# A change to a kernel

A Trainium2 kernel in Tile for eight cores. Each change is traced through the code before it is run; then its result is given, and at the end why.

## The inputs

From the reference program:

~~~python
D_MODEL = 1024
BATCH = 1
SEQ = 1024
DEPTH = 1
EPS = 1e-6
SSM_WIDTH = 512
SSM_GROUP = 16
SSM_GROUPS = SSM_WIDTH // SSM_GROUP
SSM_STATE = 64
DT_MIN = 1e-3
DT_MAX = 1e-1
NSA_HEADS = 8
NSA_KV_HEADS = 2
GQA_RATIO = NSA_HEADS // NSA_KV_HEADS
HEAD_DIM = 64
NSA_WIDTH = NSA_HEADS * HEAD_DIM
KV_WIDTH = NSA_KV_HEADS * HEAD_DIM
CMP_LEN = 32
CMP_STRIDE = 16
CMP_HIDDEN = 256
SLC_LEN = 64
N_SEL = 16
N_LOCAL = 2
WINDOW = 512
Q_BLOCK = 128
BIG = 1e4
REL_BUCKETS = 32
REL_MAX_DIST = 128
D_FF = -(-8 * D_MODEL // (3 * 256)) * 256
IN_SIZES = [SSM_WIDTH, NSA_WIDTH] + [KV_WIDTH] * 6 + [3 * NSA_HEADS, 2 * D_MODEL]
IN_COLS = sum(IN_SIZES)
IN_SPLITS = [int(v) for v in np.cumsum(IN_SIZES)[:-1]]
kernel_name = "hybrid_s5_nsa_gated_block"
~~~

The reference program's inputs, by name, type and shape, before any split over the cores:

~~~text
x: bfloat16 [1, 1024, 1024]
norm_mix_g: bfloat16 [1, 1024]
w_in: bfloat16 [1, 1024, 3864]
ssm_a_re: bfloat16 [1, 32, 64]
ssm_a_im: bfloat16 [1, 32, 64]
ssm_log_dt: bfloat16 [1, 32]
ssm_b_re: bfloat16 [1, 32, 64, 16]
ssm_b_im: bfloat16 [1, 32, 64, 16]
ssm_c_re: bfloat16 [1, 32, 16, 64]
ssm_c_im: bfloat16 [1, 32, 16, 64]
ssm_d: bfloat16 [1, 512]
ssm_w_glu: bfloat16 [1, 512, 512]
w_up_ssm: bfloat16 [1, 512, 1024]
cmp_pos_k: bfloat16 [1, 32, 64]
cmp_pos_v: bfloat16 [1, 32, 64]
cmp_w1_k: bfloat16 [1, 2048, 256]
cmp_w2_k: bfloat16 [1, 256, 64]
cmp_w1_v: bfloat16 [1, 2048, 256]
cmp_w2_v: bfloat16 [1, 256, 64]
rel_bias: bfloat16 [32, 8]
w_up_nsa: bfloat16 [1, 512, 1024]
w_out: bfloat16 [1, 1024, 1024]
norm_ffn_g: bfloat16 [1, 1024]
w_ffn_gate: bfloat16 [1, 1024, 2816]
w_ffn_up: bfloat16 [1, 1024, 2816]
w_ffn_down: bfloat16 [1, 2816, 1024]
norm_final_g: bfloat16 [1024]
~~~

## The kernel

This version passes the check below. Parts that the changes do not touch are left out, as marked.

~~~python
import math
import numpy as np
import ml_dtypes
import concourse.bass as bass
from concourse import mybir, replica_groups
from concourse.replica_groups import PhysicalAddress
BF = mybir.dt.bfloat16
F32 = mybir.dt.float32
AF = mybir.ActivationFunctionType
OP = mybir.AluOpType
AX = mybir.AxisListType
NEG = -1e30
TWO_PI = 2.0 * math.pi
MAGIC = 12582912.0
EPS = 1e-6
GROUPS = [list(range(8))]
SBUF_BYTES = 207 * 1024
S5_BYTES = 52 * 1024
def input_shard_spec():
    a = ("core_a", "core_b", "hbm")
    return {
        "x": (None, a, None),
# ... lines 23 to 37 left out
def _bucket(d):
    n = np.maximum(d, 0)
    nf = np.maximum(n, 1).astype(np.float32)
    large = 16 + (np.log(nf / np.float32(16)) / np.float32(math.log(128 / 16)) * np.float32(16)).astype(np.int32)
    large = np.minimum(large, 31)
    return np.where(n < 16, n, large)
def _onehot(d):
    oh = np.zeros((33, d.size), np.float32)
    b = _bucket(d)
    ok = d >= 0
    oh[b[ok], np.nonzero(ok)[0]] += 1.0
    oh[31, ok] -= 1.0
    oh[32, ~ok] = 1.0
    return oh
def _bf(a):
    return np.ascontiguousarray(a).astype(ml_dtypes.bfloat16)
def kernel(tc, ins, outs):
    nc = tc.nc
    V, S, P, T, D = nc.vector, nc.scalar, nc.gpsimd, nc.tensor, nc.sync
# ... lines 57 to 66 left out
    c_sel[32, np.arange(184) - 56 > 7] = 1.0
    cst = np.concatenate([c_id, c_j, c_h4, c_mask, c_ad, c_sel], axis=1)
    c_w = np.zeros((128, 4, 240), np.float32)
    for g in range(4):
        for c in range(16):
            c_w[16 * g + c, g, 112 + c] = 1.0
    oh = np.concatenate([_onehot(np.arange(368) - 143), _onehot(255 - np.arange(384))], axis=1)
    d_cst = nc.inline_tensor(_bf(cst), name="c_cst")
    d_w = nc.inline_tensor(_bf(c_w.reshape(128, 960)), name="c_wsel")
# ... lines 76 to 83 left out
    with (
        tc.sbuf_pool(name="all", bufs=1) as kp,
        tc.tile_pool(name="dram", bufs=1, space=bass.MemoryType.DRAM) as dp,
        tc.psum_pool(name="psb", bufs=2) as pb,
        tc.psum_pool(name="pss", bufs=4) as pss,
    ):
        def big(nm, dt=F32):
            return pb.tile([128, 1024 if dt == F32 else 2048], dt, name=nm, tag="big")
        def sm(nm, dt=F32):
            return pss.tile([128, 512 if dt == F32 else 1024], dt, name=nm, tag="sm")
        plan = {"phase": 0.0, "s5": 0.0}
        arenas = {"main": (0, SBUF_BYTES - S5_BYTES, []), "s5": (SBUF_BYTES - S5_BYTES, SBUF_BYTES, [])}
        def room(shape, dt, arena="main"):
            lo_, hi_, tiles = arenas[arena]
            n = int(np.prod(shape[1:])) * (4 if dt == F32 else 2)
            n = (n + 31) // 32 * 32
            at = lo_
            for lo, hi in sorted((o, o + s_) for o, s_, e_ in tiles if e_ >= plan["s5" if arena == "s5" else "phase"]) + [(hi_, hi_)]:
                if lo - at >= n:
                    return at, n
                at = max(at, hi)
            return None, n
        def sb(shape, dt, nm, end=9, arena="main"):
            off, n = room(shape, dt, arena)
            assert off is not None, (nm, n, plan["phase"])
            arenas[arena][2].append((off, n, end))
            return kp.tile(shape, dt, name=nm, offset=off, tag="at_" + nm, bufs=1)
        def phase(p):
            plan["phase"] = p
# ... lines 113 to 120 left out
        with tc.collective(replica_groups=GROUPS, shared_outs=[t_[:] for t_ in (kk, vv, qq, uq, hg, z, oall)], sems=7) as cc:
            sems = list(cc.sems)
            def exchange(dst, src, **pattern):
                sem = sems.pop(0)
                inc = cc.remote_dma_broadcast_einops(dst, src, remote_sem=sem, **pattern)
                cc.wait_inc(sem, inc, acquire=[dst])
            def a2a(dst, src, pattern):
                exchange(dst, src, rearrange=pattern)
# ... lines 129 to 131 left out
            def bulk(out, in_, depth=2, after=None):
                d_ = D.dma_start(out=out, in_=in_)
                if after is not None:
                    tc.add_manual_dep(d_.ins, after.ins.name, mybir.DependencyInfo(mybir.DependencyClass.Sync, mybir.DependencyReason.DATA), reason="bulk start")
                if len(chain) >= depth:
                    tc.add_manual_dep(d_.ins, chain[-depth].ins.name, mybir.DependencyInfo(mybir.DependencyClass.Sync, mybir.DependencyReason.DATA), reason="bulk chain")
                chain.append(d_)
# ... lines 139 to 150 left out
            CC = sb([64, 256], BF, "CC", 3.9)
# ... lines 152 to 155 left out
            def load_kv(k):
                D.dma_start(out=wkv[:, k:k + 2], in_=wr[:, k:k + 2, 1024:1816])
# ... lines 158 to 199 left out
            def spin(n):
                pz = big("spin")
                for _ in range(n):
                    T.matmul(pz[:, 0:512], zero[:, 0:128], zero[:], start=True, stop=True)
            spin(6)
            hid = sb([128, 128], BF, "hid")
            mhalf = sb([128, 1], F32, "mhalf")
            V.memset(mhalf[:], -0.5)
            warm = sb([128, 1], F32, "warm")
            S.activation(warm[:], mhalf[:], AF.Exp)
            hpi = sb([128, 1], F32, "hpi", 4, arena="s5")
            V.memset(hpi[:], 0.5 * math.pi)
# ... lines 212 to 226 left out
            def rstd_of(src, nm, junk):
                ss = sb([128, 1], F32, "ss_" + nm)
                S.activation(junk, src, AF.Square, accum_out=ss[:])
                ms = sb([128, 1], F32, "ms_" + nm)
                V.tensor_scalar(ms[:], ss[:], 1.0 / 1024, EPS, OP.mult, OP.add)
                r = sb([128, 1], F32, "r_" + nm)
                P.tensor_tensor(r[:], ms[:], mhalf[:], OP.pow)
                return r
            wgr = ins["w_ffn_gate"][0].rearrange("(p k) n -> p k n", k=8)
            wur = ins["w_ffn_up"][0].rearrange("(p k) n -> p k n", k=8)
            wdr = ins["w_ffn_down"][0].rearrange("(m p) n -> p m n", p=128)
            wgu, wdt = [], []
            def load_gu(c, after=None, e0=0, ne=2):
                w_ = 384 if c < 3 else 256
                if e0 == 0:
                    wgu.append(sb([128, 2, 8, w_], BF, "wgu%d" % c, 9, arena="s5"))
                for e in range(e0, ne):
                    bulk(wgu[c][:, e], (wgr, wur)[e][:, :, 384 * c:384 * c + w_], after=after)
                    after = None
            def load_d(c):
                n = 4 if c < 2 else 3
                t_ = sb([128, n, 1024], BF, "wd%d" % c, 9, arena="s5" if c == 0 else "main")
                wdt.append(t_)
                for e in range(0, n, 2):
                    f = min(e + 2, n)
                    bulk(t_[:, e:f], wdr[:, 4 * c + e:4 * c + f])
            def sf(shape, nm, dt=F32):
                return sb(shape, dt, nm, 4, arena="s5")
            s5v = {}
            def s5_setup():
                are, aim = lam[:, 0:4], lam[:, 4:8]
                sh3 = [128, 4, 16]
                def rnd(dst, src, E=V):
                    k_ = sf(list(dst.shape), "rk%d" % rnd.n)
                    rnd.n += 1
                    E.tensor_scalar(k_[:], src, MAGIC, None, OP.add)
                    E.tensor_scalar(k_[:], k_[:], MAGIC, None, OP.subtract)
                    E.tensor_tensor(dst, src, k_[:], OP.subtract)
# ... lines 265 to 272 left out
                th = sf([128, 4], "th")
                S.activation(th[:], xx[:], AF.Tanh, scale=0.5)
                yield
                f8 = sf([128, 4], "f8")
# ... lines 277 to 296 left out
                s1 = sf([128, 8], "s1")
                S.activation(sn[:, 0], ang[:, 0], AF.Sin, scale=TWO_PI)
                S.activation(sn[:, 1], ang[:, 1], AF.Sin, scale=-TWO_PI, bias=hpi[:])
                S.activation(s1[:], yr[:], AF.Sin, scale=TWO_PI)
                den = sf([128, 4], "den")
                t4 = sf([128, 4], "t4")
# ... lines 303 to 308 left out
                R_ = sf(sh3, "R_", BF)
                I_ = sf(sh3, "I_", BF)
                V.tensor_tensor(R_[:], mg[:], sn[:, 1].rearrange("p (g n) -> p g n", g=4), OP.mult)
                V.tensor_tensor(I_[:], mg[:], sn[:, 0].rearrange("p (g n) -> p g n", g=4), OP.mult)
                yield
                cpl = {E: [sf([128, 1024 if E is P else 512], "cpl%d%d" % (n, b), BF) for b in range(2)] for n, E in enumerate((V, P))}
                def cplx(nm, i0, n, a_, b_2, op, E):
                    o = sf([128, 4, n, 16], nm, BF)
                    sh = [128, 4, n, 16]
                    u1, u2 = (c_[:, 0:64 * n].rearrange("p (g n c) -> p g n c", g=4, n=n) for c_ in cpl[E])
                    E.tensor_tensor(u1, R_[:, :, i0:i0 + n].unsqueeze(3).to_broadcast(sh), a_[:].unsqueeze(2).to_broadcast(sh), OP.mult)
                    E.tensor_tensor(u2, I_[:, :, i0:i0 + n].unsqueeze(3).to_broadcast(sh), b_2[:].unsqueeze(2).to_broadcast(sh), OP.mult)
                    E.tensor_tensor(o[:], u1, u2, op)
                    return o
                CB = cplx("CB", 8, 8, Cb, Ca, OP.subtract, P)
# ... lines 324 to 330 left out
                tjs = sf([128, 2, 512], "tjs")
                S.activation(tjs[:, 0], angj[:, 0], AF.Sin, scale=TWO_PI)
                S.activation(tjs[:, 1], angj[:, 1], AF.Sin, scale=-TWO_PI, bias=hpi[:])
                sinT, cosT = tjs[:, 0], tjs[:, 1]
                yield
# ... lines 336 to 366 left out
                V.tensor_tensor(bs[:], tb[0][:], tb[1][:], OP.add)
                V.tensor_tensor(bx[:], tb[2][:], tb[3][:], OP.subtract)
                yield
                PBx = cplx("PBx", 7, 8, bx, bs, OP.subtract, P)
                yield
                CA = cplx("CA", 0, 16, Ca, Cb, OP.add, P)
                yield
                PB = cplx("PB", 7, 8, bs, bx, OP.add, V)
                yield
                psp = sm("ps_pt", BF)
                PT = sf([128, 8, 128], "PT", BF)
                for g in range(4):
                    T.transpose(psp[:, 128 * g:128 * g + 128], PB[:, g].rearrange("p n c -> p (n c)"), ident)
                for g in range(4):
                    T.transpose(psp[:, 512 + 128 * g:512 + 128 * g + 128], PBx[:, g].rearrange("p n c -> p (n c)"), ident)
                S.copy(PT[:].rearrange("p a b -> p (a b)"), psp[:])
                dv32 = sf([128, 4], "dv32")
                V.tensor_copy(dv32[:], dvec[:])
                dg = sf([128, 4, 128], "dg", BF)
                for g in range(4):
                    V.tensor_scalar(dg[:, g], ident, dv32[:, g:g + 1], None, OP.mult)
                rho = sf([128, 4, 128], "rho")
                P.tensor_copy(rho[:], mg[:, :, 15:16].to_broadcast([128, 4, 128]))
                P.memset(rho[:, :, 0:1], 0.0)
                s5v.update(rho=rho)
                s5v.update(PT=PT, CA=CA, CB=CB, cosT=cosT, sinT=sinT)
                yield
                psm = sm("ps_m")
                for g in range(4):
                    o = psm[:, 128 * g:128 * g + 128]
                    T.matmul(o, dg[:, g], adm, start=True, stop=False)
                    T.matmul(o, PB[:, g].rearrange("p n c -> p (n c)"), CA[:, g, 0:8].rearrange("p n c -> p (n c)"), start=False, stop=True)
                MT = sf([128, 4, 128], "MT", BF)
                V.tensor_tensor(MT[:], psm[:].rearrange("p (g m) -> p g m", g=4), mask.unsqueeze(1).to_broadcast([128, 4, 128]), OP.mult)
                s5v.update(MT=MT, rho=rho)
                yield
            def s5_run():
                uqf = uq[:].rearrange("p r t -> p (r t)")
                uqs = uqf.rearrange("p (j s) -> p s j", s=8)
                psU = sm("ps_U")
                for g in range(4):
                    for b in range(8):
                        T.matmul(psU[:, 128 * g:128 * g + 128], wselt[:, g, 112 - 16 * b:240 - 16 * b], uqs[:, 7 - b],
                                 start=(b == 0), stop=(b == 7))
                U = sf([128, 4, 128], "U", BF)
                S.copy(U[:].rearrange("p g j -> p (g j)"), psU[:])
                yield
                PT, CA, CB, cosT, sinT = (s5v[n] for n in ("PT", "CA", "CB", "cosT", "sinT"))
                psX0 = sm("ps_X0")
                psX1 = sm("ps_X1")
                for g in range(4):
                    T.matmul(psX0[:, 128 * g:128 * g + 128], PT[:, g], U[:, g], start=True, stop=True)
                for g in range(4):
                    T.matmul(psX1[:, 128 * g:128 * g + 128], PT[:, 4 + g], U[:, g], start=True, stop=True)
                W1 = sf([128, 512], "W1")
                W2 = sf([128, 512], "W2")
                V.tensor_tensor(W1[:], cosT, psX0[:], OP.mult)
                V.tensor_tensor(W2[:], sinT, psX1[:], OP.mult)
                P.tensor_tensor(W1[:], W1[:], W2[:], OP.subtract)
                yield
                G = sf([128, 512], "G")
                V.tensor_tensor_scan(G[:], s5v["rho"][:].rearrange("p g j -> p (g j)"), W1[:], 0.0, OP.mult, OP.add)
                Gv = G[:].rearrange("p (g j) -> p g j", g=4)
                P.tensor_tensor(Gc[:, :, 1:129], Gv, cosT.rearrange("p (g j) -> p g j", g=4), OP.mult)
                P.tensor_tensor(Gs[:, :, 1:129], Gv, sinT.rearrange("p (g j) -> p g j", g=4), OP.mult)
                yield
                psY = sm("ps_Y")
                for g in range(4):
                    o = psY[:, 128 * g:128 * g + 128]
                    T.matmul(o, U[:, g], s5v["MT"][:, g], start=True, stop=False)
                    T.matmul(o, Gc[:, g, 0:128], CA[:, g, 8:16].rearrange("p n c -> p (n c)"), start=False, stop=False)
                    T.matmul(o, Gs[:, g, 0:128], CB[:, g].rearrange("p n c -> p (n c)"), start=False, stop=True)
                y32 = W2
                S.copy(y32[:], psY[:])
                yield
                y2 = W1
                P.tensor_tensor(y2[:], y32[:], y32[:], OP.mult)
                P.tensor_scalar(y2[:], y2[:], 0.044715, 1.0, OP.mult, OP.add)
                P.tensor_tensor(y2[:], y2[:], y32[:], OP.mult)
                yield
                S.activation(y2[:], y2[:], AF.Tanh, scale=math.sqrt(2.0 / math.pi))
                V.tensor_scalar(y32[:], y32[:], 0.5, None, OP.mult)
                yield
                zsend = sb([128, 8, 64], BF, "zsend", 4, arena="s5")
                for g in range(4):
                    z_last = V.scalar_tensor_tensor(zsend[:, :, 16 * g:16 * g + 16], y2[:, 128 * g:128 * g + 128].rearrange("p (t c) -> p t c", t=8), 1.0,
                                           y32[:, 128 * g:128 * g + 128].rearrange("p (t c) -> p t c", t=8), OP.add, OP.mult)
                a2a(z[:], zsend[:], "R (S j) t f -> S (j t) R f")
                plan["s5"] = 4.5
                load_gu(0, after=z_last)
                load_gu(1, ne=1)
            setup = s5_setup()
            def step(n, gen=setup):
                for _ in range(n):
                    next(gen, None)
            xn = sb([128, 1024], BF, "xn")
            xv = x[:].rearrange("t (p k) -> t k p", k=8)
            gmb = gmix[:].unsqueeze(2).to_broadcast([128, 8, 128])
            psx = sm("ps_xT", BF)
            psv = psx[:].rearrange("p (k t) -> p k t", k=8)
            for k in range(8):
                T.transpose(psv[:, k], xv[:, k], ident)
            ss1 = sb([128, 1], F32, "ss1")
            prod = sb([128, 8, 128], F32, "prod", 0)
            hhi = sb([128, 8, 128], BF, "hhi", 4)
            hlo = sb([128, 8, 128], BF, "hlo", 0)
            for hh in range(2):
                sl = slice(4 * hh, 4 * hh + 4)
                V.tensor_tensor(prod[:, sl], psv[:, sl], gmb[:, sl], OP.mult)
                S.copy(hhi[:, sl], prod[:, sl])
            S.activation(xn[:], x[:], AF.Square, accum_out=ss1[:])
            for hh in range(2):
                sl = slice(4 * hh, 4 * hh + 4)
                V.tensor_tensor(hlo[:, sl], prod[:, sl], hhi[:, sl], OP.subtract)
            ms1 = sb([128, 1], F32, "ms1")
            V.tensor_scalar(ms1[:], ss1[:], 1.0 / 1024, EPS, OP.mult, OP.add)
            r1 = sb([128, 1], F32, "r1")
            P.tensor_tensor(r1[:], ms1[:], mhalf[:], OP.pow)
            wselt = sb([64, 4, 240], BF, "wselt", 4)
            w1bd = sb([128, 32, 128], BF, "w1bd", 2)
            P.memset(w1bd[0:64, :, 64:128], 0.0)
            P.memset(w1bd[64:128, :, 0:64], 0.0)
            r8 = sb([128, 1], F32, "r8")
            spin(1)
            psa = sm("ps_a", BF)
            T.transpose(psa[:, 0:4], A4[:, 0:128], ident[0:4, 0:4])
            T.transpose(psa[:, 4:8], A4[:, 128:256], ident[0:4, 0:4])
            T.transpose(psa[:, 64:128], CC[:, 0:128], ident[0:64, 0:64])
            T.transpose(psa[:, 128:192], CC[:, 128:256], ident[0:64, 0:64])
            lam = sb([128, 8], F32, "lam", 4, arena="s5")
            V.tensor_copy(lam[:], psa[:, 0:8])
            Ca = sb([128, 4, 16], BF, "Ca", 4, arena="s5")
            Cb = sb([128, 4, 16], BF, "Cb", 4, arena="s5")
            V.tensor_copy(Ca[:].rearrange("p g c -> p (g c)"), psa[:, 64:128])
            V.tensor_scalar(Ca[64:128].rearrange("p g c -> p (g c)"), psa[64:128, 64:128], -1.0, None, OP.mult)
            V.tensor_scalar(Cb[:].rearrange("p g c -> p (g c)"), psa[:, 128:192], -1.0, None, OP.mult)
            step(2)
            spin(2)
            pkv1 = sm("ps_kv1")
            pkv2 = sm("ps_kv2")
            for k in range(8):
                T.matmul(pkv1[:, 0:512], hhi[:, k], wkv[:, k, 0:512], start=(k == 0), stop=False, skip_group_check=True)
                T.matmul(pkv2[:, 0:280], hhi[:, k], wkv[:, k, 512:792], start=(k == 0), stop=False, skip_group_check=True)
                T.matmul(pkv1[:, 256:384], hlo[:, k], wkv[:, k, 256:384], start=False, stop=(k == 7), skip_group_check=True)
                T.matmul(pkv2[:, 0:128], hlo[:, k], wkv[:, k, 512:640], start=False, stop=(k == 7), skip_group_check=True)
            psr = big("ps_tab")
            kx = [sb([128, 2, 128], BF, "kx%d" % t, 0) for t in range(3)]
            S.activation(kx[2][:].rearrange("p g (t c) -> p t g c", t=2), pkv1[:, 0:256].rearrange("p (t g c) -> p t g c", t=2, g=2), AF.Copy, scale=r1[:])
            for t, pp, o_ in ((1, pkv2, 0), (0, pkv1, 256)):
                src = pp[:, o_:o_ + 128].rearrange("p (g c) -> p g c", g=2)
                V.tensor_scalar(kx[t][:, :, 0:64], src, r1[:], None, OP.mult)
                V.scalar_tensor_tensor(kx[t][:, :, 64:128], src, r1[:], kx[t][:, :, 0:64], OP.mult, OP.subtract)
            step(2)
            pq = sm("ps_q")
            def q_mm(ks):
                for k in ks:
                    for hl in range(2):
                        T.matmul(pq[:], (hhi, hlo)[hl][:, k], wq[:, k], start=(hl == 0 and k == 0), stop=(hl == 1 and k == 7))
            q_mm(range(4))
            ksend = sb([128, 8, 3, 128], BF, "ksend", 0)
            for g in range(2):
                psk = big("ps_kt%d" % g, BF) if g == 0 else sm("ps_kt%d" % g, BF)
                for t in range(3):
                    T.transpose(psk[:, 128 * t:128 * t + 128], kx[t][:, g], ident)
                ksv = ksend[:, 4 * g:4 * g + 4].rearrange("p r t f -> p r (t f)")
                e_ = V.tensor_copy if g == 0 else S.copy
                e_(ksv, psk[:, 0:384].unsqueeze(1).to_broadcast([128, 4, 384]))
            T.matmul(psr[0:1, 0:368], tab[:], oht[:, 0:368], start=True, stop=True)
            T.matmul(psr[0:1, 512:896], tab[:], oht[:, 368:752], start=True, stop=True)
            rows = sb([1, 752], BF, "rows", 0)
            V.tensor_copy(rows[:, 0:368], psr[0:1, 0:368])
            V.tensor_copy(rows[:, 368:752], psr[0:1, 512:896])
            a2a(kk[:], ksend[:], "R p S t f -> S p R t f")
            step(1)
            q_mm(range(4, 8))
            drow = dp.tile([1, 752], BF, name="drow")
            D.dma_start(out=drow[:], in_=rows[:])
            hk = sb([128, 256], BF, "hk", 4)
            dra = drow[:]
            D.dma_start(out=hk[:], in_=bass.AP(dra.tensor, dra.offset + 368, [[1, 128], [1, 256]]))
            D.dma_start(out=fz[0:16, :], in_=bass.AP(dra.tensor, dra.offset, [[16, 16], [1, 128]]))
            vsend = sb([128, 8, 131], BF, "vsend", 0)
            for t, pp, o_ in ((0, pkv1, 384), (1, pkv2, 128)):
                src = pp[:, o_:o_ + 128].rearrange("p (g c) -> p g c", g=2).unsqueeze(2).to_broadcast([128, 2, 4, 64])
                dst = vsend[:, :, 64 * t:64 * t + 64].rearrange("p (g r) c -> p g r c", g=2)
                if t == 0:
                    V.tensor_scalar(dst, src, r1[:], None, OP.mult)
                else:
                    S.activation(dst, src, AF.Copy, scale=r1[:])
            V.tensor_scalar(vsend[:, :, 128:131], pkv2[:, 256:280].rearrange("p (s c) -> p s c", s=8), r1[:], None, OP.mult)
            V.tensor_scalar(r8[:], r1[:], 0.125, None, OP.mult)
# ... lines 558 to 561 left out
            def u_mm(ks):
                for k in ks:
                    T.matmul(pu[:], hhi[:, k], wu_[:, k], start=(k == 0), stop=(k == 7))
            V.tensor_scalar(qx[:, :, 0], pqv, r8[:], None, OP.mult)
            u_mm(range(4))
            for b in range(2):
# ... lines 568 to 570 left out
                for h in range(4):
                    T.transpose(psq[:, 128 * h:128 * h + 128], qx[:, 4 * b + h].rearrange("p a c -> p (a c)"), ident)
                q_last = (S.copy if b == 0 else V.tensor_copy)(qsend[:, hs_].rearrange("p s t -> p (s t)"), psq[:, 0:512])
            a2a(qq[:], qsend[:], "R p S f -> S p R f")
            a2a(vv[:], vsend[:], "R p S f -> S p R f")
            w1_ = D.dma_start(out=w1bd[0:64, :, 0:64], in_=ins["cmp_w1_k"][0].rearrange("(l d) h -> d l h", d=64))
            tc.add_manual_dep(w1_.ins, q_last.ins.name, mybir.DependencyInfo(mybir.DependencyClass.Sync, mybir.DependencyReason.DATA), reason="behind q")
# ... lines 578 to 583 left out
            d_gs = nc.inline_tensor(np.concatenate([np.tile(np.array([[1.0, 0.0]], np.float32), (4 * 128, 1)),
                                                    np.tile(np.array([[0.0, 1.0]], np.float32), (4 * 128, 1))]), name="c_gsel")
# ... lines 586 to 590 left out
            ux = sb([128, 512], BF, "ux", 0)
            S.activation(ux[:], pu[:], AF.Copy, scale=r1[:])
            step(2)
            psut = sm("ps_ut", BF)
# ... lines 595 to 599 left out
            step(1)
            S.activation(warm[:], mhalf[:], AF.Exp)
            wbr = []
            for t in range(4):
                t_ = sb([128, 8, 512], BF, "wbr%d" % t, 4)
                for h in range(2):
                    bulk(t_[:, 4 * h:4 * h + 4], wr[:, 4 * h:4 * h + 4, 1816 + 512 * t:1816 + 512 * t + 512], after=q_last if t == 0 else None)
                wbr.append(t_)
            psp_ = sm("ps_pos", BF)
# ... lines 609 to 624 left out
            pCT = sb([128, 4, 128], BF, "pCT", 4)
            st = {}
            phase(2.5)
            wglu = sb([128, 4, 512], BF, "wglu", 5)
# ... lines 629 to 657 left out
            def stage1(u, i, t):
                j0 = 0 if t == 0 else max(0, i - 4)
                n = i + 1 - j0
                ps = big("pS")
                scores(ps, i, t, j0)
                V.tensor_reduce(mx[:, i, t:t + 1], ps[:, 0:128 * n], axis=AX.X, op=OP.max, negate=True)
                st[u] = (ps, j0, n)
            def exps(u, i, t):
                ps, j0, n = st[u]
                S.activation(eP[u % 3][:, 0:128 * n], ps[:, 0:128 * n], AF.Exp, bias=mx[:, i, t:t + 1], accum_out=sums[:, i, t:t + 1])
            def flip(u, i, t):
                ps, j0, n = st[u]
                pt = sm("pT", BF)
                for e in range(n):
                    T.transpose(pt[:, 128 * e:128 * e + 128], eP[u % 3][:, 128 * e:128 * e + 128], ident)
                (S.copy if t == 0 or u < 9 else V.tensor_copy)(pTs[u % 3][:, 0:128 * n], pt[:, 0:128 * n])
            def pv(u, i, t):
                ps, j0, n = st.pop(u)
                if t == 0:
                    st[i, "o"] = sm("pO")
                pO = st[i, "o"]
                for e in range(n):
                    T.matmul(pO[:, 64 * t:64 * t + 64], pTs[u % 3][:, 128 * e:128 * e + 128], vv[:, j0 + e, 64 * t:64 * t + 64], start=(e == 0), stop=(e == n - 1))
                if t == 1:
                    S.copy(obuf[:, i, 0:128], pO[:, 0:128])
            def combine(i0, i1, E=V):
                n = i1 - i0
                sl = sums[:, i0:i1]
                V.tensor_scalar(sl, sl, 1e-30, None, OP.max)
                V.reciprocal(sl, sl)
                V.tensor_tensor(sl, sl, gat[:, i0:i1], OP.mult)
                ob = obuf[:, i0:i1].rearrange("p i (t c) -> p i t c", t=3)
                E.tensor_tensor(ob, ob, sl.unsqueeze(3).to_broadcast([128, n, 3, 64]), OP.mult)
                E.tensor_tensor(ob[:, :, 0], ob[:, :, 0], ob[:, :, 1], OP.add)
                st["sent"] = E.tensor_tensor(osend[:, i0:i1], ob[:, :, 0], ob[:, :, 2], OP.add)
            def compress():
                psh = sm("ps_hb")
# ... lines 695 to 712 left out
                yield
                S.activation(hy[:], hy[:], AF.Tanh, scale=math.sqrt(2.0 / math.pi))
                V.tensor_scalar(hx[:], hx[:], 0.5, None, OP.mult)
                hs = sb([128, 64], BF, "hs", 4)
# ... lines 717 to 719 left out
            def w2_masks():
                for g in range(2):
                    V.tensor_scalar(w2m[0:64, 4 * g:4 * g + 4, 0:64], w2r[0:64], gsel[0:64, g:g + 1], None, OP.mult)
                    V.tensor_scalar(w2m[0:64, 4 * g:4 * g + 4, 64:128], w2r[0:64], gsel[0:64, g:g + 1], None, OP.mult)
                    V.tensor_scalar(w2m[64:128, 4 * g:4 * g + 4, 128:192], w2r[64:128], gsel[64:128, g:g + 1], None, OP.mult)
                yield
            def cmp_branch():
# ... lines 727 to 743 left out
                for i in range(8):
# ... lines 745 to 747 left out
                    T.matmul(o, fz[:], selc[:, 56 - 8 * i:120 - 8 * i], start=False, stop=True)
                V.tensor_reduce(mx[:, :, 2], pc[:].rearrange("p (i n) -> p i n", i=8), axis=AX.X, op=OP.max, negate=True)
                V.tensor_scalar(mx[:, :, 2], mx[:, :, 2], 1e20, None, OP.min)
                sc = sb([128, 8, 64], F32, "sc", 4)
                V.tensor_tensor(sc[:], pc[:].rearrange("p (i n) -> p i n", i=8), mx[:, :, 2:3].to_broadcast([128, 8, 64]), OP.add)
                S.activation(eC[:].rearrange("p i n -> p (i n)"), sc[:].rearrange("p i n -> p (i n)"), AF.Exp)
                yield
                ptc = sm("pTc", BF)
                for i in range(4):
                    T.transpose(ptc[:, 128 * i:128 * i + 128], eC[:, 2 * i:2 * i + 2].rearrange("p a n -> p (a n)"), ident)
                V.tensor_copy(pCT[:].rearrange("p a n -> p (a n)"), ptc[:, 0:512])
                yield
                V.tensor_reduce(sums[:, :, 2], eC[:], axis=AX.X, op=OP.add)
                poc = sm("pOc")
                for i in range(8):
                    T.matmul(poc[:, 64 * i:64 * i + 64], pCT[:, i // 2], vct[:, i % 2], start=True, stop=True)
                S.copy(obuf[:, :, 128:192], poc[:].rearrange("p (i c) -> p i c", i=8))
                yield
            def tok_t(src, nm):
                p_ = sm("pt_" + nm, BF)
                o = sb([128, 4, 128], BF, nm, 9)
                for k in range(4):
                    T.transpose(p_[:, 128 * k:128 * k + 128], src[:, 128 * k:128 * k + 128], ident)
                V.tensor_copy(o[:].rearrange("p k t -> p (k t)"), p_[:, 0:512])
                return o
            ztl = {}
            def nsa_gates():
                S.activation(gat[:, :, 2:3], vv[:, :, 128:129], AF.Tanh, scale=0.5)
                S.activation(gat[:, :, 0:2], vv[:, :, 129:131], AF.Tanh, scale=0.5)
                V.tensor_scalar(gat[:], gat[:], 0.5, 0.5, OP.mult, OP.add)
                yield
            def z_tail():
                zT = tok_t(z[:].rearrange("p r f -> p (r f)"), "zT")
                pgl = sm("pgl")
                for m in range(4):
                    for k in range(4):
                        T.matmul(pgl[:, 128 * m:128 * m + 128], wglu[:, k, 128 * m:128 * m + 128], zT[:, k], start=(k == 0), stop=(k == 3))
                gl = sb([128, 512], BF, "gl", 9)
                S.activation(gl[:], pgl[:], AF.Tanh, scale=0.5)
                yield
                z2 = sb([128, 4, 128], BF, "z2", 9)
                V.scalar_tensor_tensor(z2[:].rearrange("p k t -> p (k t)"), gl[:], 1.0, zT[:].rearrange("p k t -> p (k t)"), OP.add, OP.mult)
                yield
                ta = sb([128, 2, 512], BF, "ta", 9)
                tb_ = sb([128, 2, 512], BF, "tb_", 9)
                for n in range(2):
                    pa = sm("pa")
                    for k in range(4):
                        T.matmul(pa[:], z2[:, k], wus[:, k, 512 * n:512 * n + 512], start=(k == 0), stop=(k == 3))
                    V.scalar_tensor_tensor(ta[:, n], gT[:, n], 1.0, pa[:], OP.add, OP.mult)
                    yield
                ztl.update(ta=ta, tb_=tb_)
            def gates():
                for qd in range(4):
                    pg = sm("pg")
                    for h in range(2):
                        for k in range(4 * h, 4 * h + 4):
                            T.matmul(pg[:], hhi[:, k], wbr[qd][:, k], start=(k == 0), stop=(k == 7))
                        if h == 1:
                            S.activation(gT[:, qd], pg[:], AF.Tanh, scale=r05[:])
                        yield
            def send_u():
                step(2)
                usend = sb([64, 8, 128], BF, "usend", 0)
                psutv = psut[0:64, :].rearrange("p (s t) -> p s t", s=8)
                S.copy(usend[:, 0:4], psutv[:, 0:4])
                u_last = S.copy(usend[:, 4:8], psutv[:, 4:8])
                a2a(uq[:], usend[:], "R p S f -> S p R f")
                step(1)
            units = [(i, t) for i in (7, 3, 6, 2, 5, 4, 1, 0) for t in range(2)]
            gens = {"s": setup, "r": s5_run(), "c": cmp_branch(), "g": gates(), "z": z_tail(), "a": nsa_gates(), "w": w2_masks()}
            plan_it = ['', 's c', 'c s', 'r w a', 'r', 's c', 'r g c', 'g', 'r g', 'r c g', 'c g', 'r g c', 'r g c', 'c', 'z', 'z', '', '', '']
            nu = len(units)
            for u in range(nu + 3):
                if u < nu:
                    stage1(u, *units[u])
                if 0 <= u - 2 < nu:
                    flip(u - 2, *units[u - 2])
                if u < nu:
                    exps(u, *units[u])
                if u == 1:
                    send_u()
                if u >= 3:
                    pv(u - 3, *units[u - 3])
                for g in plan_it[u].replace(" ", ""):
                    next(gens[g], None)
                for i0, i1, e_ in {13: [(5, 8, P)], 14: [(2, 5, P)], 18: [(0, 2, V)]}.get(u, ()):
                    combine(i0, i1, e_)
            a2a(oall[:], osend[:], "R p S f -> S p R f")
            for g in 'zzgz':
                next(gens[g], None)
            phase(4.5)
            load_gu(1, after=st["sent"], e0=1)
            load_gu(2)
            load_gu(3)
            load_d(0)
            load_d(1)
            load_d(2)
            gfin = sb([128, 1024], BF, "gfin", 9)
            D.dma_start(out=gfin[:], in_=bass.AP(ins["norm_final_g"], 0, [[0, 128], [1, 1024]]))
            hTx = sb([128, 8, 128], BF, "hTx")
            part = sb([128, 1024], BF, "part")
            gffn32 = sb([128, 8], F32, "gffn32")
            P.tensor_copy(gffn32[:], gffn[:])
            fin = [sb([128, 1024], BF, "fin%d" % r) for r in range(7)]
            for t_ in fin:
                P.memset(t_[:], 0.0)
            order.__exit__(None, None, None)
        phase(5)
        with tc.collective(replica_groups=GROUPS, shared_outs=[hTx[:], part[:]] + [t_[:] for t_ in fin], sems=9) as c2:
            order = tc.manual_schedule(engines={mybir.EngineType.PE, mybir.EngineType.DVE, mybir.EngineType.Activation, mybir.EngineType.Pool})
            order.__enter__()
            ta, tb_ = (ztl[n] for n in ("ta", "tb_"))
            tT = sb([128, 8, 128], BF, "tT", 9)
            ptt = [sm("ptt%d" % n) for n in range(2)]
            for n in range(2):
                for k in range(4):
                    T.matmul(ptt[n][:, 128 * k:128 * k + 128], ta[:, n, 128 * k:128 * k + 128], hid[:], start=(k == 0), stop=False, skip_group_check=True)
            oT = tok_t(oall[:].rearrange("p r f -> p (r f)"), "oT")
            pn = []
            for n in range(2):
                pn.append(sm("pn%d" % n))
                for k in range(4):
                    T.matmul(pn[n][:], oT[:, k], wun[:, k, 512 * n:512 * n + 512], start=(k == 0), stop=(k == 3))
            for n in range(2):
                V.scalar_tensor_tensor(tb_[:, n], gT[:, 2 + n], 1.0, pn[n][:], OP.add, OP.mult)
                for k in range(4):
                    T.matmul(ptt[n][:, 128 * k:128 * k + 128], tb_[:, n, 128 * k:128 * k + 128], ident, start=False, stop=(k == 3), skip_group_check=True)
                S.copy(tT[:, 4 * n:4 * n + 4].rearrange("p k t -> p (k t)"), ptt[n][:])
            pw = []
            x1 = sb([128, 1024], F32, "x1", 9)
            ss2 = sb([128, 3], F32, "ss2")
            for n, k0, k1 in ((0, 0, 4), (1, 0, 4), (2, 0, 4), (0, 4, 8), (1, 4, 8), (2, 4, 8)):
                h_ = slice(*((0, 512), (512, 768), (768, 1024))[n])
                w_ = h_.stop - h_.start
                if k0 == 0:
                    pw.append(sm("pw%d" % n))
                for k in range(k0, k1):
                    T.matmul(pw[n][:, 0:w_], tT[:, k], wout[:, k, h_], start=(k == 0), stop=(k == 7))
                if k1 == 8:
                    V.scalar_tensor_tensor(x1[:, h_], pw[n][:, 0:w_], 0.5, x[:, h_], OP.mult, OP.add)
                    S.activation(xn[:, h_], x1[:, h_], AF.Square, accum_out=ss2[:, n:n + 1])
            spin(12)
            ms2 = sb([128, 1], F32, "ms2")
            V.tensor_reduce(ms2[:], ss2[:], axis=AX.X, op=OP.add)
            V.tensor_scalar(ms2[:], ms2[:], 1.0 / 1024, EPS, OP.mult, OP.add)
            r2 = sb([128, 1], F32, "r2")
            P.tensor_tensor(r2[:], ms2[:], mhalf[:], OP.pow)
            h2 = sb([128, 1024], BF, "h2", 9)
            h2v = h2[:].rearrange("t (p k) -> t k p", k=8)
            x1v = x1[:].rearrange("t (p k) -> t k p", k=8)
            hT2 = sb([128, 8, 128], BF, "hT2", 9)
            V.tensor_scalar(h2v[:, 0:5], x1v[:, 0:5], r2[:], None, OP.mult)
            S.activation(h2v[:, 5:8], x1v[:, 5:8], AF.Copy, scale=r2[:])
            ps2 = [sm("ps_h2%d" % hh, BF) for hh in range(2)]
            for hh in range(2):
                for k in range(4):
                    T.transpose(ps2[hh][:, 128 * k:128 * k + 128], h2v[:, 4 * hh + k], ident)
                if hh == 0:
                    for k in range(4):
                        S.activation(hT2[:, k], ps2[0][:, 128 * k:128 * k + 128], AF.Copy, scale=gffn32[:, k:k + 1])
                else:
                    V.tensor_tensor(hT2[:, 4:8], ps2[1][:, 0:512].rearrange("p (k t) -> p k t", k=4),
                                    gffn[:, 4:8].unsqueeze(2).to_broadcast([128, 4, 128]), OP.mult)
            order.__exit__(None, None, None)
            def to_peer(dst, src, sem):
                for arm in tc.SwitchCoreId([mybir.EngineType.Pool], n=128):
                    to = replica_groups.get_hbm_peer(arm.pa)
                    c2.remote_dma(dst, src, remote_sem=c2.sems[sem], pid=to.peer_pid, routing_id=to.peer_routing_id, dma_engine_mask=to.peer_dma_mask)
                c2.wait_inc(c2.sems[sem], 16, acquire=[dst])
            to_peer(hTx[:], hT2[:], 0)
            act = [sb([128, 11, 128], BF, "act%d" % b, 9) for b in range(2)]
            def gate_up(src, dst):
                for m0 in range(0, 11, 2):
                    nb = min(2, 11 - m0)
                    pf = sm("pf")
                    for e in range(2):
                        for b in range(nb):
                            m = m0 + b
                            for k in range(8):
                                T.matmul(pf[:, 256 * e + 128 * b:256 * e + 128 * b + 128], wgu[m // 3][:, e, k, 128 * (m % 3):128 * (m % 3) + 128], src[:, k],
                                         start=(k == 0), stop=(k == 7))
                    w_ = 128 * nb
                    tg = tgs[(m0 // 2) % 2]
                    t2 = t2s[(m0 // 2) % 2]
                    S.activation(tg[:, 0:w_], pf[:, 0:w_], AF.Tanh, scale=0.5)
                    V.scalar_tensor_tensor(t2[:, 0:w_], tg[:, 0:w_], 1.0, pf[:, 0:w_], OP.add, OP.mult)
                    V.tensor_tensor(dst[:, m0:m0 + nb].rearrange("p m t -> p (m t)"), t2[:, 0:w_], pf[:, 256:256 + w_], OP.mult)
            PIECES = [(0, 512), (512, 768), (768, 1024)]
            def down(a_, pieces):
                pd = []
                for n, (c0, c1) in enumerate(pieces):
                    pd.append(sm("pd%d" % n))
                    for m in range(11):
                        T.matmul(pd[n][:, 0:c1 - c0], a_[:, m], wdt[m // 4][:, m % 4, c0:c1], start=(m == 0), stop=(m == 10))
                return pd
            tgs = [sb([128, 256], F32, "tg%d" % b) for b in range(2)]
            t2s = [sb([128, 256], F32, "t2_%d" % b) for b in range(2)]
            gate_up(hT2, act[0])
            gate_up(hTx, act[1])
            pdx = down(act[1], [(0, 512), (512, 1024)])
            psend = sb([128, 1024], BF, "psend")
            S.activation(psend[:, 0:512], pdx[0][:], AF.Copy, scale=0.5)
            V.tensor_scalar(psend[:, 512:1024], pdx[1][:], 0.5, None, OP.mult)
            to_peer(part[:], psend[:], 1)
            pd = down(act[0], PIECES)
            x2 = sb([128, 1024], F32, "x2", 9)
            ss3 = sb([128, 3], F32, "ss3")
            xg = sb([128, 1024], F32, "xg", 9)
            for n in range(2):
                h_ = slice(512 * n, 512 * n + 512)
                V.tensor_tensor(x1[:, h_], x1[:, h_], part[:, h_], OP.add)
            for n in range(3):
                h_ = slice(*PIECES[n])
                V.scalar_tensor_tensor(x2[:, h_], pd[n][:, 0:h_.stop - h_.start], 0.5, x1[:, h_], OP.mult, OP.add)
                S.activation(xn[:, h_], x2[:, h_], AF.Square, accum_out=ss3[:, n:n + 1])
                (P if n == 2 else V).tensor_tensor(xg[:, h_], x2[:, h_], gfin[:, h_], OP.mult)
            ms3 = sb([128, 1], F32, "ms3")
            V.tensor_reduce(ms3[:], ss3[:], axis=AX.X, op=OP.add)
            V.tensor_scalar(ms3[:], ms3[:], 1.0 / 1024, EPS, OP.mult, OP.add)
            r3 = sb([128, 1], F32, "r3")
            P.tensor_tensor(r3[:], ms3[:], mhalf[:], OP.pow)
            yo = sb([128, 1024], BF, "yo", 9)
            V.tensor_scalar(yo[:, 0:576], xg[:, 0:576], r3[:], None, OP.mult)
            S.activation(yo[:, 576:1024], xg[:, 576:1024], AF.Copy, scale=r3[:])
            for arm in tc.SwitchCoreId([mybir.EngineType.Pool], n=256):
                rank = arm.logical % 8
                if rank == 0:
                    for r in range(1, 8):
                        src = replica_groups.logical_to_physical_core_id(arm.logical + r, arm.node_id_4)
                        mask_ = replica_groups.get_dma_mask_from_physical(src, arm.pa.phys)
                        c2.wait_inc(c2.sems[1 + r], bin(mask_).count("1"), acquire=[fin[r - 1][:]])
                else:
                    to = PhysicalAddress.from_phys(replica_groups.logical_to_physical_core_id(arm.logical - rank, arm.node_id_4))
                    c2.remote_dma(fin[rank - 1][:], yo[:], remote_sem=c2.sems[1 + rank], pid=to.pnc, routing_id=to.rid,
                                  dma_engine_mask=replica_groups.get_dma_mask_from_physical(arm.pa.phys, to.phys))
        D.dma_start(out=outs[0][0, 0:128], in_=yo[:])
        for r in range(1, 8):
            D.dma_start(out=outs[0][0, 128 * r:128 * r + 128], in_=fin[r - 1][:])
~~~

## The check

Each version is built for the chip and then run in the instruction-level simulator with its race detector on. The run must end, and the outputs must be finite and agree with the reference within bounds. A version can fail by a data race, a semaphore race, a deadlock, NaN or inf, wrong values, a read of memory that it has not written, or a refusal by the build. The simulator fills memory that was never written with NaN and refuses most reads of bytes that still belong to an earlier tile. Tile gives a tile its slot at its first write; tiles of one tag take their slots in the order in which the code first writes them, while other ready work may be reordered; a deadlock over slots is found when the kernel is built.

## Change 1, to the kernel above

~~~diff
--- before.py
+++ after.py
@@ -454,7 +454,6 @@
                 a2a(z[:], zsend[:], "R (S j) t f -> S (j t) R f")
                 plan["s5"] = 4.5
                 load_gu(0, after=z_last)
-                load_gu(1, ne=1)
             setup = s5_setup()
             def step(n, gen=setup):
                 for _ in range(n):
@@ -837,7 +836,7 @@
             for g in 'zzgz':
                 next(gens[g], None)
             phase(4.5)
-            load_gu(1, after=st["sent"], e0=1)
+            load_gu(1, after=st["sent"])
             load_gu(2)
             load_gu(3)
             load_d(0)
@@ -886,13 +885,12 @@
                     T.matmul(pw[n][:, 0:w_], tT[:, k], wout[:, k, h_], start=(k == 0), stop=(k == 7))
                 if k1 == 8:
                     V.scalar_tensor_tensor(x1[:, h_], pw[n][:, 0:w_], 0.5, x[:, h_], OP.mult, OP.add)
-                    S.activation(xn[:, h_], x1[:, h_], AF.Square, accum_out=ss2[:, n:n + 1])
+                    S.activation(xn[:, h_], x1[:, h_], AF.Square, scale=1.0 / 32, accum_out=ss2[:, n:n + 1])
             spin(12)
             ms2 = sb([128, 1], F32, "ms2")
-            V.tensor_reduce(ms2[:], ss2[:], axis=AX.X, op=OP.add)
-            V.tensor_scalar(ms2[:], ms2[:], 1.0 / 1024, EPS, OP.mult, OP.add)
+            V.tensor_scalar(ms2[:], ss2[:, 0:1], ss2[:, 1:2], EPS, OP.add, OP.add)
             r2 = sb([128, 1], F32, "r2")
-            P.tensor_tensor(r2[:], ms2[:], mhalf[:], OP.pow)
+            P.tensor_scalar(r2[:], ss2[:, 2:3], ms2[:], -0.5, OP.add, OP.pow)
             h2 = sb([128, 1024], BF, "h2", 9)
             h2v = h2[:].rearrange("t (p k) -> t k p", k=8)
             x1v = x1[:].rearrange("t (p k) -> t k p", k=8)
@@ -933,7 +931,7 @@
                     S.activation(tg[:, 0:w_], pf[:, 0:w_], AF.Tanh, scale=0.5)
                     V.scalar_tensor_tensor(t2[:, 0:w_], tg[:, 0:w_], 1.0, pf[:, 0:w_], OP.add, OP.mult)
                     V.tensor_tensor(dst[:, m0:m0 + nb].rearrange("p m t -> p (m t)"), t2[:, 0:w_], pf[:, 256:256 + w_], OP.mult)
-            PIECES = [(0, 512), (512, 768), (768, 1024)]
+            PIECES = [(0, 512), (512, 896), (896, 1024)]
             def down(a_, pieces):
                 pd = []
                 for n, (c0, c1) in enumerate(pieces):
@@ -957,16 +955,17 @@
             for n in range(2):
                 h_ = slice(512 * n, 512 * n + 512)
                 V.tensor_tensor(x1[:, h_], x1[:, h_], part[:, h_], OP.add)
+            ms3 = sb([128, 1], F32, "ms3")
+            r3 = sb([128, 1], F32, "r3")
             for n in range(3):
                 h_ = slice(*PIECES[n])
                 V.scalar_tensor_tensor(x2[:, h_], pd[n][:, 0:h_.stop - h_.start], 0.5, x1[:, h_], OP.mult, OP.add)
-                S.activation(xn[:, h_], x2[:, h_], AF.Square, accum_out=ss3[:, n:n + 1])
-                (P if n == 2 else V).tensor_tensor(xg[:, h_], x2[:, h_], gfin[:, h_], OP.mult)
-            ms3 = sb([128, 1], F32, "ms3")
-            V.tensor_reduce(ms3[:], ss3[:], axis=AX.X, op=OP.add)
-            V.tensor_scalar(ms3[:], ms3[:], 1.0 / 1024, EPS, OP.mult, OP.add)
-            r3 = sb([128, 1], F32, "r3")
-            P.tensor_tensor(r3[:], ms3[:], mhalf[:], OP.pow)
+                S.activation(xn[:, h_], x2[:, h_], AF.Square, scale=1.0 / 32, accum_out=ss3[:, n:n + 1])
+                if n == 1:
+                    V.tensor_scalar(ms3[:], ss3[:, 0:1], ss3[:, 1:2], EPS, OP.add, OP.add)
+                if n == 2:
+                    P.tensor_scalar(r3[:], ss3[:, 2:3], ms3[:], -0.5, OP.add, OP.pow)
+                (P if n == 1 else V).tensor_tensor(xg[:, h_], x2[:, h_], gfin[:, h_], OP.mult)
             yo = sb([128, 1024], BF, "yo", 9)
             V.tensor_scalar(yo[:, 0:576], xg[:, 0:576], r3[:], None, OP.mult)
             S.activation(yo[:, 576:1024], xg[:, 576:1024], AF.Copy, scale=r3[:])
@@ -983,4 +982,4 @@
                                   dma_engine_mask=replica_groups.get_dma_mask_from_physical(arm.pa.phys, to.phys))
         D.dma_start(out=outs[0][0, 0:128], in_=yo[:])
         for r in range(1, 8):
-            D.dma_start(out=outs[0][0, 128 * r:128 * r + 128], in_=fin[r - 1][:])
+            (D if r < 4 else S).dma_start(out=outs[0][0, 128 * r:128 * r + 128], in_=fin[r - 1][:])
~~~

### Trace

1. The diff, in order.
 - `s5_run`: `load_gu(1, ne=1)` is removed. This touches tile `wgu1` in arena "s5", the `bulk` chain and the D queue.
 - After the unit loop: `load_gu(1, after=st["sent"], e0=1)` becomes `load_gu(1, after=st["sent"])`, so both halves of `wgu1` load here.
 - Second norm: Square gets `scale=1.0 / 32`; `ms2` becomes a V.tensor_scalar over `ss2[:, 0:1]` and `ss2[:, 1:2]`; `r2` becomes a Pool tensor_scalar over `ss2[:, 2:3]`.
 - `PIECES` becomes widths 512, 384 and 128. It touches the `pd` PSUM tiles of tag "sm", `x2`, `xg` and `xn`.
 - Final norm: `ms3` and `r3` are declared before the loop and computed inside it; the Pool piece of `xg` moves from n=2 to n=1.
 - Output: stores with r of 4 to 7 go out from S instead of D.

2. Who creates `wgu1`? `load_gu` appends to `wgu` only when `e0 == 0`. Before, the call in `s5_run` created it and the second call filled e=1. Now the second call has e0=0, so it appends and loops `range(0, 2)`. The list order is c=0 (in `s5_run`), then 1, 2, 3, so `wgu[c][:, e]` and `wgu[m // 3]` index the right tiles. m runs 0..10: m=3 reads `wgu[1]` columns 0..127, m=9 reads `wgu[3]`, m=10 reads its columns 128..255 out of 256. Both e=0 and e=1 of `wgu[1]` are written before `gate_up`.

3. Does `s5_run` reach its end before `load_gu(1)`? Otherwise `wgu[1]` would be appended first. Its yields are after U, W1, Gc/Gs, y32, y2 and the 0.5 multiply, six in all, so the seventh `next` runs the tail. In `plan_it`, 'r' occurs at u = 3, 4, 6, 8, 9, 11, 12: seven times. The tail runs at u=12, before the loop ends at u=18.

4. Arena placement. `plan["s5"] = 4.5` is still set in the tail, so when `wgu1` is placed the "s5" arena counts only tiles with end at or above 4.5. `wgu0` was placed at the tail, `wgu1` now after the loop. The printed code between (`z_tail`, `tok_t`, `combine`) uses the default arena "main". `wgu1` takes 2*8*384*2 = 12288 bytes as before, and the order wgu0, wgu1, wgu2, wgu3, wd0 is unchanged. The hidden part of `cmp_branch` cannot be checked, but the printed placement gives the same offsets and the same total.

5. Could the DMA order hang? Trips of `bulk`: gu0e0 waits `z_last`, then gu0e1; later gu1e0 waits `st["sent"]` and chain[-2] = gu0e0; gu1e1 has `after = None` and waits gu0e1; gu2e0 waits gu1e0. Every edge points back to an earlier instruction. `st["sent"]` is last set by `combine(0, 2, V)` at u=18, which needs `pv` and `gat` results and none of the loads behind it. gu1e1 has lost its direct edge to "sent", but that edge only timed the load; the overlap with earlier tiles in the arena is Tile's tracked dependency and remains. No cycle appears.

6. The arithmetic of the new norm. Per the Trainium skill (ScalarE: Activation LUTs), an ACTIVATE computes func(scale * in + bias), so Square with 1/32 gives x*x/1024, and the accumulator sums that. Three columns: ss2[0] + ss2[1] + EPS goes to `ms2`; then (ss2[2] + ms2) ** -0.5. This equals (sum/1024 + EPS) ** -0.5, the old value. 1/32 is a power of two, so scaling loses no precision. EPS enters once and the division by 1024 once.

7. Are the new operands legal? `V.tensor_scalar(ms2[:], ss2[:, 0:1], ss2[:, 1:2], EPS, ...)` has an SBUF tensor, one fp32 [128, 1] pointer scalar and one immediate. The skill's VectorE page allows a scalar operand of either kind. All start at partition 0, so the quadrant rule for unequal starts is not met. The Pool instruction reads `ss2[:, 2:3]` and `ms2`, both SBUF, so the ban on PSUM for GpSimd does not apply. Whether `OP.pow` as the second op of a Pool tensor_scalar is accepted is not stated by the Trainium skill; the printed kernel shows Pool running `OP.pow` in tensor_tensor and Pool running two-op tensor_scalar. This stays a small residual risk, with no printed line pointing to a refusal.

8. Are ss2 reads ordered? ACT writes columns 0, 1, 2 in the loop; V reads 0 and 1, Pool reads 2 and `ms2`. These are cross-engine reads of tracked tiles, so Tile inserts the waits. Within the manual order, ACT and V finish their items without needing `r2`: Square n=2 precedes, `ms2` comes next, then Pool, then `h2v` on V and ACT. No engine's head waits for something behind it on another.

9. `PIECES` by hand. n=0: columns 0..511, pd width 512, one full 2 KiB bank. n=1: 512..895, width 384. n=2: 896..1023, width 128. Each piece has its own "sm" tile with start at m=0 and stop at m=10, so no two groups share a bank. The number of tiles is still three out of four slots, so the tag's sequence of first writes is unchanged. `h_.stop - h_.start` gives 512, 384, 128, matching the writes. `pw` uses its own literal slices and is untouched; `x1 + part` uses 512-wide halves that cover every column read.

10. The final loop. n=0: x2, Square into ss3[0], V xg[0:512]. n=1: Square into ss3[1], then `ms3` from ss3[0] and ss3[1], Pool xg[512:896]. n=2: Square into ss3[2], then `r3` from ss3[2] and `ms3`, V xg[896:1024]. `ms3` is written one trip before it is read, and all of ss3 is written before its readers. `xg` is covered: 512 + 384 + 128 = 1024. `yo` reads 0:576 on V, spanning the V and Pool pieces, and 576:1024 on ACT; both follow the writers through the tracked tile. `xg` on Pool reads SBUF tiles only.

11. The output stores. S issues r = 4..7, reading `fin[3]`..`fin[6]`. On rank 0, Pool's `wait_inc(..., acquire=[fin[r - 1][:]])` is the recorded writer of each tile; does it order only D? The acquire names the tile rather than an issuing engine, and the stores come after the `c2` block, so ACT's DMA takes its dependency on the tile as D's does. On other ranks `fin` holds the memset zeros. Rows 128*r are disjoint per r, so the two queues write no common bytes. The DMA page says a plain DMA issued from ACT is HWDGE, like one from SP.

12. Weighing. No printed line gives a certain failure. The riskiest new access is ACT's read of `fin[3]`..`fin[6]`, closed by `acquire=[fin[r - 1][:]]`; next is Pool's `OP.add, OP.pow` form, whose acceptance rests on the builder. The forecast is that the version passes, with small weight on a refusal.

Verdict before the run: it passes the check (chance of passing: 88 in 100).

### Result

The version was refused by the build.

~~~text
AssertionError: tensor_scalar on nc.gpsimd: op0=add and op1=pow must each be one of bypass, add, subtract, mult, max, min, is_equal, is_gt, is_ge, is_le, is_lt, the Pool engine's TENSOR_SCALAR op set (neuron-cc: NCC_IXCG966 "Instruction engine check failed (Pool)"; a bit-vector op pair is a Vector-engine-only form there, NCC_IBIR766). not_equal and the bit-vector ops run on nc.vector.tensor_scalar; divide, pow, mod and abs_max on neither engine's tensor_scalar
~~~

## Trying a fix

The message refuses a tensor_scalar on nc.gpsimd with op0=add and op1=pow: pow is outside Pool's TENSOR_SCALAR set, and the message adds that neither engine's tensor_scalar takes it. Step 7 of the trace left this form open. The change brought it in twice: the line that writes `r2` from `ss2[:, 2:3]` and `ms2`, and the line in the n == 2 arm that writes `r3` from `ss3[:, 2:3]` and `ms3`. The message names no tile, but both lines carry the pair. A repair can add on an allowed form and take the power as the kernel already does, with a Pool tensor_tensor against `mhalf`, which holds -0.5. Two Pool instructions per norm keep the change's split of the sum, its 1/32 scale and the place of `r3` in the loop. Moving the line to Vector would be refused as well.

~~~diff
--- before.py
+++ after.py
@@ -891,5 +891,6 @@
             V.tensor_scalar(ms2[:], ss2[:, 0:1], ss2[:, 1:2], EPS, OP.add, OP.add)
             r2 = sb([128, 1], F32, "r2")
-            P.tensor_scalar(r2[:], ss2[:, 2:3], ms2[:], -0.5, OP.add, OP.pow)
+            P.tensor_tensor(r2[:], ss2[:, 2:3], ms2[:], OP.add)
+            P.tensor_tensor(r2[:], r2[:], mhalf[:], OP.pow)
             h2 = sb([128, 1024], BF, "h2", 9)
             h2v = h2[:].rearrange("t (p k) -> t k p", k=8)
@@ -965,5 +966,6 @@
                     V.tensor_scalar(ms3[:], ss3[:, 0:1], ss3[:, 1:2], EPS, OP.add, OP.add)
                 if n == 2:
-                    P.tensor_scalar(r3[:], ss3[:, 2:3], ms3[:], -0.5, OP.add, OP.pow)
+                    P.tensor_tensor(r3[:], ss3[:, 2:3], ms3[:], OP.add)
+                    P.tensor_tensor(r3[:], r3[:], mhalf[:], OP.pow)
                 (P if n == 1 else V).tensor_tensor(xg[:, h_], x2[:, h_], gfin[:, h_], OP.mult)
             yo = sb([128, 1024], BF, "yo", 9)
~~~

No tensor_scalar carries pow any more, and `OP.pow` in a Pool tensor_tensor with `mhalf` is the form that passed before. The values stay (sum/1024 + EPS) ** -0.5. No tile is added, so the space totals stand. The in-place step reads the same partitions that the add wrote, and Tile tracks it. The remaining risk is a second fault that the refusal hid, such as the Activation-queue stores or the later load of `wgu1`; the trace found none. Chance of passing: 91 in 100.

The patched version passed the check.

The pass confirms that the build accepts both norms with pow back in a Pool tensor_tensor, and that the results agree with the reference. The two hunks were run together, so neither is proven alone, and the patched version was not run on a chip. The patch cures the fault for the check. It gives up only the fusion of add and power into one Pool instruction per norm; the add could also run on Vector.

## Why change 1 failed

The builder tests each op of a Pool tensor_scalar against a fixed list for that instruction form; an op that Pool accepts in another form gains nothing by it. The rule comes from the message alone. Before the change, each of the two norms added its three partial sums in Vector instructions and gave Pool a single tensor_tensor against `mhalf`, a form outside that list's reach.

On a chip. The build refuses this version, so no program exists and nothing reaches a chip.

The trace in hindsight. Step 7 went wrong. It reached the deciding op, left its acceptance open, and then passed it because "the printed kernel shows Pool running `OP.pow` in tensor_tensor and Pool running two-op tensor_scalar". That joined two legal forms into a third that no line shows. The printed two-op Pool tensor_scalar, `P.tensor_scalar(y2[:], y2[:], 0.044715, 1.0, OP.mult, OP.add)`, uses only mult and add. Every power printed in the kernel before the change, for `r` in `rstd_of` and for `r1`, `r2` and `r3`, is a `P.tensor_tensor` against `mhalf`. Holding a constant exponent in a tile, where an immediate would be simpler, hinted that the immediate form was unavailable. Step 12 then ranked this second, behind the stores issued from S, which the patched version keeps. Its "No printed line gives a certain failure" is false: the new lines for `r2` and `r3` are each refused.

Step 11 calls `wait_inc` Pool's and "the recorded writer of each tile". By default it executes nothing on any engine: it declares a count, and this core's later reads and writes of the tile in `acquire=` wait for that count. The step's conclusion, that the stores from S wait as those from D do, still holds.

To carry over. When a change fuses ops into a Pool tensor_scalar, check each op for that instruction form: a pow that Pool accepts in tensor_tensor is refused by the builder in tensor_scalar, on Pool and on Vector alike.
